# A change to a kernel

A Trainium2 kernel in Tile. Each change is traced through the code before it is run; then its result is given, and at the end why.

## The inputs

From the reference program:

~~~python
D_MODEL = 1024
BATCH = 1
SEQ = 1024
DEPTH = 2
CHUNK = 64
N_META = 16
Q_BLOCK = 128
D_MIX = D_MODEL
NORM_EPS = 1e-6
SUBLN_EPS = 1e-5
NEG = -1e30
FOX_HEADS = 4
FOX_HD = D_MODEL // 16
FOX_W = FOX_HEADS * FOX_HD
FORGET_BIAS_CENTER = 3.0
DIFF_HEADS = 4
DIFF_HD = D_MODEL // 16
DIFF_VD = 2 * DIFF_HD
DIFF_W = DIFF_HEADS * DIFF_VD
ALIBI_SLOPES = tuple(2.0 ** (-8.0 * (h + 1) / DIFF_HEADS) for h in range(DIFF_HEADS))
POOL_WINDOWS = (2, 4, 8, 16)
POOL_GROUPS = len(POOL_WINDOWS)
POOL_W = D_MIX - FOX_W - DIFF_W
POOL_GD = POOL_W // POOL_GROUPS
IN_SIZES = (FOX_W, FOX_W, FOX_W, FOX_W, FOX_HEADS,
            2 * DIFF_HEADS * DIFF_HD, 2 * DIFF_HEADS * DIFF_HD, DIFF_W, DIFF_W,
            POOL_W, POOL_W)
IN_DIM = sum(IN_SIZES)
IN_OFFSETS = tuple(int(o) for o in np.cumsum(IN_SIZES)[:-1])
kernel_name = 'hymba_fox_diff_pool_chunk_causal'
_drawn_inputs = setup_inputs
def setup_inputs(seed: int = 0) -> dict:
    key = jax.random.key(seed)
    ks = jax.random.split(key, 14)
    f32 = jnp.float32
    x = jax.random.normal(ks[0], (BATCH, SEQ, D_MODEL), f32)
    meta_tokens = jax.random.normal(ks[1], (N_META, D_MODEL), f32)
    norm_g = 1.0 + 0.02 * jax.random.normal(ks[2], (DEPTH, D_MODEL), f32)
    w_in = jax.random.normal(ks[3], (DEPTH, D_MODEL, IN_DIM), f32) * D_MODEL ** -0.5
    b_f = FORGET_BIAS_CENTER + 0.5 * jax.random.normal(ks[4], (DEPTH, FOX_HEADS), f32)
    lam_q1 = 0.1 * jax.random.normal(ks[5], (DEPTH, DIFF_HD), f32)
    lam_k1 = 0.1 * jax.random.normal(ks[6], (DEPTH, DIFF_HD), f32)
    lam_q2 = 0.1 * jax.random.normal(ks[7], (DEPTH, DIFF_HD), f32)
    lam_k2 = 0.1 * jax.random.normal(ks[8], (DEPTH, DIFF_HD), f32)
    subln_g = 1.0 + 0.02 * jax.random.normal(ks[9], (DEPTH, DIFF_VD), f32)
    w_pool = jax.random.normal(ks[10], (DEPTH, POOL_GROUPS, POOL_GD, POOL_GD), f32) * POOL_GD ** -0.5
    pool_scale = 1.0 + 0.1 * jax.random.normal(ks[11], (DEPTH, POOL_W), f32)
    w_out = jax.random.normal(ks[12], (DEPTH, D_MIX, D_MODEL), f32) * D_MIX ** -0.5
    final_g = 1.0 + 0.02 * jax.random.normal(ks[13], (D_MODEL,), f32)
    return {'x': x, 'meta_tokens': meta_tokens, 'norm_g': norm_g, 'w_in': w_in, 'b_f': b_f,
            'lam_q1': lam_q1, 'lam_k1': lam_k1, 'lam_q2': lam_q2, 'lam_k2': lam_k2,
            'subln_g': subln_g, 'w_pool': w_pool, 'pool_scale': pool_scale,
            'w_out': w_out, 'final_g': final_g}
def setup_inputs(seed=0):
    import zlib
    import numpy as np
    out = dict(_drawn_inputs(seed))
    spreads = {}
    factors = {'norm_g': 2.745, 'subln_g': 6.669, 'final_g': 2.739}
    for name, (base, spread) in spreads.items():
        noise = np.random.default_rng([zlib.crc32(name.encode()), seed]).standard_normal(out[name].shape)
        drawn = base * np.exp(spread * noise) if base else spread * noise
        out[name] = __import__('jax').numpy.asarray(drawn.astype(out[name].dtype))
    for name, factor in factors.items():
        out[name] = (out[name] * factor).astype(out[name].dtype)
    return out
~~~

## The kernel

This version passes the check below. Parts that the changes do not touch are left out, as marked.

~~~python
import math
from contextlib import ExitStack
import concourse.bass as bass
import concourse.tile as tile
from concourse import mybir
from concourse._compat import with_exitstack
F32 = mybir.dt.float32
F32R = mybir.dt.float32r
BF16 = mybir.dt.bfloat16
AF = mybir.ActivationFunctionType
ALU = mybir.AluOpType
D = 1024
S = 1024
META = 16
T = META + S
DEPTH = 2
# ... lines 17 to 20 left out
HP = 2000
EPS = 1e-6
SUB_EPS = 1e-5
SLOPES = (2.0 ** -2, 2.0 ** -4, 2.0 ** -6, 2.0 ** -8)
CHUNKS = ((0, 348), (348, 346), (694, 346))
V_CHUNKS = ((0, 400), (400, 384), (784, 256))
FQ, FK, FV, FZ, FG = 0, 256, 512, 768, 1024
DQ, DK, DV, DZ = 1028, 1540, 2052, 2564
PU, PZ = 3076, 3332
def _width_chunks(w):
    n = -(-w // 512)
    step = -(-w // n)
# ... lines 33 to 58 left out
):
    nc = tc.nc
    PS = bass.MemoryType.PSUM
    const = ctx.enter_context(tc.tile_pool(name="const", bufs=1))
    big = ctx.enter_context(tc.tile_pool(name="big", bufs=1))
    sb = ctx.enter_context(tc.tile_pool(name="sb", bufs=1))
    small = ctx.enter_context(tc.tile_pool(name="small", bufs=4))
    dram = ctx.enter_context(tc.tile_pool(name="dram", bufs=1, space=bass.MemoryType.DRAM))
    ps = ctx.enter_context(tc.tile_pool(name="ps", bufs=1, space=PS))
    uid = [0]
    def nm(s):
        uid[0] += 1
        return f"{s}_{uid[0]}"
    def row(s):
        return sb.tile([128, T], F32, tag="row", name=nm(s), bufs=8)
# ... lines 74 to 80 stand in the diff
        return small.tile([128, n], F32, tag=f"sm{n}", name=nm(s), bufs=24 if n == 1 else 6)
    def psP():
        return ps.tile([128, 512], F32, tag="P", name=nm("psP"), bufs=2)
    def psS():
        return ps.tile([128, 512], F32, tag="S", name=nm("psS"), bufs=3)
    def psT():
        return ps.tile([128, 512], F32, tag="T", name=nm("psT"), bufs=2)
    def psO():
        return ps.tile([128, 512], F32, tag="O", name=nm("psO"), bufs=1)
    def f32(ap):
        return ap.bitcast(F32)
    def mm(o, w, m, start, stop):
        nc.tensor.matmul(o, w, m, start=start, stop=stop)
    identf = const.tile([128, 128], F32, name="identf")
# ... lines 95 to 99 left out
    nc.vector.tensor_copy(idr, identf)
    nc.vector.tensor_copy(maskr, maskf[:, :128])
    dist = const.tile([128, T], F32, name="dist")
    nc.sync.dma_start(dist, c_dist)
    rcnt = const.tile([128, 2, 16], F32, name="rcnt")
# ... lines 105 to 114 stand in the diff
    nc.vector.memset(sub_eps, SUB_EPS)
    invw = const.tile([128, 2], F32, name="invw")
    for g in range(4):
        nc.vector.memset(invw[64 * (g % 2) : 64 * (g % 2) + 64, g // 2 : g // 2 + 1], 0.5 ** (g + 1))
    mix_d = dram.tile([8, 128, T], F32, name="mix_d")
    h_d = dram.tile([T, D], F32, name="h_d")
    c_d = dram.tile([DEPTH, 4, T], F32, name="c_d")
# ... lines 122 to 126 left out
        junk = sb.tile([128, D], BF16, tag="half", name=nm("junk"), bufs=4)[:np_]
        ss = sm("ss")[:np_]
        nc.scalar.activation(junk, t, AF.Square, accum_out=ss)
# ... lines 130 to 134 left out
    def split_psum(hi, lo, src):
        nc.scalar.activation(hi, src, AF.Copy)
        nc.vector.tensor_tensor(out=lo, in0=src, in1=f32(hi), op=ALU.subtract)
    def to_hnT(HT, hn, np_, col):
        nb = 4 if np_ == 128 else 8
        for g in range(8 // nb):
            pt = psT()
            for i in range(nb):
                k = nb * g + i
                nc.tensor.transpose(pt[:, i * np_ : (i + 1) * np_], hn[:, 128 * k : 128 * k + 128], identf[:np_, :np_])
# ... lines 145 to 151 stand in the diff
        wh = []
        for half in range(2):
            wr = sb.tile([128, 4, 128], F32, tag="wr", name=nm("wr"), bufs=3)
            nc.sync.dma_start(
                wr[:, :, :n],
                w_in[l, 512 * half : 512 * half + 512, off : off + n].rearrange("(k p) f -> p k f", p=128),
            )
            ws = sb.tile([128, 2, 4, 128], F32R, tag="ws", name=nm("ws"), bufs=3)
            nc.scalar.activation(ws[:, 0, :, :n], wr[:, :, :n], AF.Copy)
# ... lines 161 to 179 stand in the diff
        wr = wr.rearrange("p a b -> p (a b)")[:, :32].rearrange("p (k f) -> p k f", k=8)
        nc.sync.dma_start(wr, w_in[l, :, FG : FG + 4].rearrange("(k p) f -> p k f", p=128))
        nc.vector.tensor_copy(wg, zero.unsqueeze(1).to_broadcast([128, 8, 36]))
        nc.vector.tensor_copy(wg[:, :, 0:4], wr)
        nc.vector.tensor_tensor(out=wg[:, :, 32:36], in0=wr, in1=f32(wg[:, :, 0:4]), op=ALU.subtract)
# ... lines 185 to 191 stand in the diff
                mm(pt[:36, :n], wg[:, kk, :], HT[:, 1, kk, c0 : c0 + n], False, kk == 7)
# ... lines 193 to 198 stand in the diff
        nc.vector.scalar_tensor_tensor(out=na, in0=mn, scalar=2.0, in1=gx, op0=ALU.mult, op1=ALU.subtract)
        nc.scalar.activation(na, na, AF.Exp)
        nc.scalar.activation(na, na, AF.Ln, bias=1.0)
        nc.vector.tensor_tensor(out=na, in0=na, in1=mn, op=ALU.subtract)
        nc.vector.memset(gx, 1.0)
        nc.vector.tensor_tensor_scan(out=mn, data0=gx, data1=na, initial=0.0, op0=ALU.mult, op1=ALU.add)
        nc.sync.dma_start(c_d[l], mn)
    def unit_offsets(u):
        if u < 2:
            return FQ + 128 * u, FK + 128 * u, FV + 128 * u, FZ + 128 * u
# ... lines 209 to 231 stand in the diff
                v6 = v4.rearrange("p i (m s e) -> p i m s e", m=2, s=2)
                for m in range(2):
                    split_psum(v6[:, :, m, m, :], v6[:, :, m, 1 - m, :], src[:, :, m, :])
            else:
                split_psum(v4[:, :, 0:128], v4[:, :, 128:256], pv.rearrange("p (i e) -> p i e", i=k))
# ... lines 237 to 240 left out
            if fox:
                nc.vector.tensor_copy(VM, zero[:96].to_broadcast([96, 256]))
            for m in range(2 if fox else 1):
                n = 64 if fox else 128
                d, e = slice(192 * m, 192 * m + n), slice(64 * m, 64 * m + n)
                nc.scalar.activation(VM[:, d], pv[:, e], AF.Copy, scale=m96)
# ... lines 247 to 290 stand in the diff
        w = 16 if j < 0 else META + 128 * (j + 1)
        r = slice(64 * m, 64 * m + 64)
        q, c = st["Q"][max(j, 0) // 2]
        q = q[:, :, q0 - c : q0 - c + nq]
        K = st["K"][m]
        sc = -1.0 if st["fox"] else -SLOPES[st["u"] - 2]
        mx = sm("mx", 4)[:nq]
        chunks = _width_chunks(w)
        for i, (c0, n) in enumerate(chunks):
            pt = psS()[:nq, :n]
            last = i == len(chunks) - 1
            masked = last and st["fox"]
            mm(pt, q[:, m], K[:, c0 : c0 + n], True, False)
            mm(pt, q[r, 2], K[r, c0 : c0 + n], False, not masked)
            if masked:
                mm(pt[:, n - nq : n], idr[:, :nq], maskr[:, :nq], False, True)
            nc.vector.tensor_tensor_reduce(
                out=dst[:, c0 : c0 + n], in0=pt, in1=bias[:, c0 : c0 + n], scale=sc,
                scalar=3e38 if i == 0 else mx[:, i - 1 : i], op0=ALU.add, op1=ALU.min, accum_out=mx[:, i : i + 1])
        den = sm("den")[:nq]
        nc.scalar.activation(dst[:, :w], dst[:, :w], AF.Exp, scale=-1.0, bias=mx[:, len(chunks) - 1 : len(chunks)], accum_out=den)
# ... lines 312 to 440 stand in the diff
        full, up = slice(0, 128), slice(64, 128)
        a = row("wa")
        window(a, ut, 1, full)
        b = row("wb")
        if t == 0:
            window(b, a, 2, up)
            nc.scalar.activation(b[0:64], a[0:64], AF.Copy)
            s = b
        else:
            window(b, a, 2, full)
            window(a, b, 4, full)
            window(b, a, 8, up)
            nc.scalar.activation(b[0:64], a[0:64], AF.Copy)
            s = b
        hd = sm("hd", 16)
        nc.vector.tensor_tensor(out=hd, in0=s[:, :16], in1=rcnt[:, t, :], op=ALU.mult)
        nc.vector.tensor_tensor(out=hd, in0=hd, in1=ut[:, :16], op=ALU.subtract)
# ... lines 458 to 464 stand in the diff
        for i in range(2):
            nc.sync.dma_start(wp[64 * i : 64 * i + 64, 64 * i : 64 * i + 64], w_pool[l, 2 * t + i])
        wps = sb.tile([128, 2, 128], F32R, tag="wps", name=nm("wps"), bufs=1)
        nc.vector.tensor_copy(wps[:, 0], wp)
# ... lines 469 to 493 stand in the diff
            nc.sync.dma_start(lv[:, i], a[l].partition_broadcast(128))
        sums = sm("ls", 2)
        for i in range(2):
            nc.vector.scalar_tensor_tensor(
                out=lv[:, 2 * i], in0=lv[:, 2 * i], scalar=1.0, in1=lv[:, 2 * i + 1], op0=ALU.mult, op1=ALU.mult,
                accum_out=sums[:, i : i + 1])
        nc.scalar.activation(sums, sums, AF.Exp)
        li = 0.8 - 0.6 * math.exp(-0.3 * l)
        nl = small.tile([128, 1], F32, tag="nlam", name=nm("nlam"), bufs=2)
# ... lines 503 to 509 stand in the diff
            if k < 2:
                wr = kt("wo", F32)
            elif k < 4:
                if k == 2:
                    vv = sb.tile([128, 2, D], F32, tag="VV", name=nm("wo"), bufs=2)
                wr = vv[:, k - 2]
            else:
# ... lines 517 to 554 stand in the diff
                hns.append((res, np_, col))
# ... lines 556 to 590 stand in the diff
    import numpy as np
    p = np.arange(128)[:, None]
    c = np.arange(T)[None, :]
    dist = -np.abs(p - c + (T - 128)).astype(np.float32)
# ... lines 595 to 606 left out
def kernel(**inputs):
# ... lines 608 to 612 left out
    for name, a in [(n, inputs[n]) for n in _INS] + list(_tables().items()):
        a = _np.ascontiguousarray(a)
        arrays[f"in_{name}_dram"] = a
        args.append(nc.dram_tensor(f"in_{name}_dram", a.shape, mybir.dt.from_np(a.dtype), kind="ExternalInput").ap())
    args.append(nc.dram_tensor("out_0_dram", (1, S, D), F32, kind="ExternalOutput").ap())
# ... lines 618 to 621 left out
~~~

## The check

Each version is built for the chip and then run in the instruction-level simulator with its race detector on. The run must end, and the outputs must be finite and agree with the reference within bounds. A version can fail by a data race, a semaphore race, a deadlock, NaN or inf, wrong values, a read of memory that it has not written, or a refusal by the build. The simulator fills memory that was never written with NaN and refuses most reads of bytes that still belong to an earlier tile. Tile gives a tile its slot at its first write; tiles of one tag take their slots in the order in which the code first writes them, while other ready work may be reordered; a deadlock over slots is found when the kernel is built. The race detector takes semaphore waits and drains, with what follows from them, as order. Queue order serves between TensorE's matmuls and transposes, except in the row-tile case below; on another engine it does not order a compute instruction's write after an earlier compute instruction's read, whatever the distance. It also counts as data races, when nothing orders them, two engines on one PSUM bank and 32-partition quadrant, reads included; two matmuls from different row tiles of one tiling mode into one bank and quadrant; and two Pool instructions in which different Q7 cores both read or both write the same 16 partitions, the cores being counted from each operand's start partition. A wait on an engine's compute instruction covers its earlier compute instructions. Most reads of SBUF or PSUM bytes last written under another tensor's name are refused, padding included.

## Change 1, to the kernel above

~~~diff
--- before.py
+++ after.py
@@ -74,7 +74,7 @@
     def half_row(s):
         return sb.tile([128, 528], F32, tag="half", name=nm(s), bufs=4)
     def tmp(s):
-        return small.tile([128, 348], F32, tag="tmp", name=nm(s), bufs=4)
+        return small.tile([128, 348], F32, tag="tmp", name=nm(s), bufs=3)
     def kt(s, dt=F32R):
         return sb.tile([128, T], dt, tag="k", name=nm(s), bufs=4)
     def sm(s, n=1):
@@ -105,10 +105,12 @@
     nc.sync.dma_start(rcnt, c_cnt.rearrange("g p t -> p g t"))
     m96 = const.tile([96, 1], F32, name="m96")
     nc.sync.dma_start(m96, c_m96)
-    ones = const.tile([128, 128], F32, name="ones")
-    nc.vector.memset(ones, 1.0)
     zero = const.tile([128, 1], F32, name="zero")
     nc.vector.memset(zero, 0.0)
+    one = const.tile([128, 1], F32, name="one")
+    nc.vector.memset(one, 1.0)
+    onesr = const.tile([128, 128], F32R, name="onesr")
+    nc.vector.tensor_copy(onesr, one.to_broadcast([128, 128]))
     nhalf = const.tile([128, 1], F32, name="nhalf")
     nc.vector.memset(nhalf, -0.5)
     sub_eps = const.tile([128, 1], F32, name="sub_eps")
@@ -145,7 +147,7 @@
             src = pt[:, : nb * np_].rearrange("p (a b) -> p a b", a=nb)
             split_psum(HT[:, 0, nb * g : nb * g + nb, col : col + np_], HT[:, 1, nb * g : nb * g + nb, col : col + np_], src)
     def thrice(src, np_):
-        t = small.tile([128, 96], F32, tag="m3", name=nm("m3"), bufs=4)[:np_]
+        t = small.tile([128, 96], F32, tag="m3", name=nm("m3"), bufs=3)[:np_]
         nc.gpsimd.tensor_copy(t.rearrange("p (r c) -> p r c", r=3), src[:, 0:32].unsqueeze(1).to_broadcast([np_, 3, 32]))
         return t
     def load_w(l, off, n=128):
@@ -161,19 +163,67 @@
             nc.gpsimd.tensor_tensor(out=ws[:, 1, :, :n], in0=wr[:, :, :n], in1=f32(ws[:, 0, :, :n]), op=ALU.subtract)
             wh.append(ws)
         return wh
-    def proj(l, HT, off, evac, chunks=CHUNKS):
-        with tc.high_priority(HP):
-            wh = load_w(l, off)
-        for c0, n in chunks:
-            pt = psP()[:, :n]
-            for kk in range(8):
-                w = wh[kk // 4][:, :, kk % 4, :]
-                hi, lo = HT[:, 0, kk, c0 : c0 + n], HT[:, 1, kk, c0 : c0 + n]
-                mm(pt, w[:, 0, :], hi, kk == 0, False)
-                mm(pt, w[:, 0, :], lo, False, False)
-                mm(pt, w[:, 1, :], hi, False, kk == 7)
+    later = []
+    def defer(n, fn):
+        later.append([n, fn])
+    def tick():
+        for e in later:
+            e[0] -= 1
+        while later and later[0][0] <= 0:
+            later.pop(0)[1]()
+    class Stream:
+        def __init__(self, gen):
+            self.gen, self.spent, self.live = gen, 0.0, True
+        def step(self):
+            c = next(self.gen, None)
+            if c is None:
+                self.live = False
+                return
+            self.spent += c
+            tick()
+        def drain(self):
+            while self.live:
+                self.step()
+    def flush():
+        while later:
+            tick()
+    def interleave(steps, stream, total):
+        whole = sum(c for _, c, _ in steps)
+        done = 0.0
+        for fn, c, gate in steps:
+            while stream.live and (stream.spent < total * done / whole or (gate and not gate())):
+                stream.step()
+            fn()
+            done += c
+        stream.drain()
+    def proj_chunk(HT, wh, evac, c0, n):
+        pt = psP()[:, :n]
+        for kk in range(8):
+            w = wh[kk // 4][:, :, kk % 4, :]
+            hi, lo = HT[:, 0, kk, c0 : c0 + n], HT[:, 1, kk, c0 : c0 + n]
+            mm(pt, w[:, 0, :], hi, kk == 0, False)
+            mm(pt, w[:, 0, :], lo, False, False)
+            mm(pt, w[:, 1, :], hi, False, kk == 7)
+            if kk == 7:
+                with tc.high_priority(HP):
+                    evac(pt, c0, n)
+            if kk % 2:
+                yield 6 * (n / 2.4 + 2.5)
+    def projections(l, HT, items, wh=None):
+        def load(off):
             with tc.high_priority(HP):
-                evac(pt, c0, n)
+                return load_w(l, off)
+        nxt = wh or load(items[0][0])
+        for i, (off, evac, chunks, begin, end) in enumerate(items):
+            if begin:
+                begin()
+            wh, nxt = nxt, None
+            for c, (c0, n) in enumerate(chunks):
+                if c == 0 and i + 1 < len(items):
+                    nxt = load(items[i + 1][0])
+                yield from proj_chunk(HT, wh, evac, c0, n)
+            if end:
+                end()
     def forget_gates(l, HT):
         wg = sb.tile([128, 8, 36], F32R, tag="wr", name=nm("wg"), bufs=3)
         wr = sb.tile([128, 4, 128], F32, tag="wr", name=nm("wrg"), bufs=3)
@@ -185,7 +235,7 @@
         bf = small.tile([4, 1], F32, tag="bf", name=nm("bf"), bufs=2)
         nc.sync.dma_start(bf, b_f[l].rearrange("(f o) -> f o", o=1))
         gx = row("gx")[:4]
-        for c0, n in CHUNKS:
+        def chunk(c0, n):
             pt = psP()
             for kk in range(8):
                 mm(pt[:36, :n], wg[:, kk, :], HT[:, 0, kk, c0 : c0 + n], kk == 0, False)
@@ -193,6 +243,8 @@
             t = tmp("gt")[:4, :n]
             nc.scalar.activation(t, pt[32:36, :n], AF.Copy)
             nc.vector.scalar_tensor_tensor(out=gx[:, c0 : c0 + n], in0=pt[:4, :n], scalar=bf, in1=t, op0=ALU.add, op1=ALU.add)
+        return chunk, lambda: gate_sums(l, gx)
+    def gate_sums(l, gx):
         mn = row("mn")[:4]
         nc.vector.tensor_scalar(out=mn, in0=gx, scalar1=0.0, scalar2=None, op0=ALU.min)
         na = row("na")[:4]
@@ -209,23 +261,26 @@
         h = u - 2
         return DQ + 128 * h, DK + 128 * h, DV + 128 * h, DZ + 128 * h
     def silu2(dst, src, n):
-        t = tmp("th")[:, :n]
+        t = small.tile([128, 348], F32, tag="th", name=nm("th"), bufs=2)[:, :n]
         nc.scalar.activation(t, src, AF.Tanh, scale=0.5)
+        dst = t if dst is None else dst
         nc.vector.scalar_tensor_tensor(out=dst, in0=t, scalar=1.0, in1=src, op0=ALU.add, op1=ALU.mult)
+        return dst
     def proj_unit(l, HT, u):
         fox = u < 2
         oq, ok, ov, _ = unit_offsets(u)
         st = {}
-        VV = sb.tile([128, 8, 256], F32R, tag="VV", name=nm("VV"), bufs=2)
-        VM = sb.tile([96, 256], F32R, tag="VM", name=nm("VM"), bufs=2)
         def ev_v(pt, c0, n):
             vt = sb.tile([128, 400], F32, tag="vt", name=nm("vt"), bufs=2)
             nc.scalar.activation(vt[:, :n], pt, AF.Copy)
+            defer(3, lambda: v_tiles(vt, c0, n))
+        def v_tiles(vt, c0, n):
             b = 0 if c0 else META
             k0, k = (c0 + b - META) // 128, (n - b) // 128
             pv = psT()[:, : 128 * k]
             for i in range(k):
                 nc.tensor.transpose(pv[:, 128 * i : 128 * i + 128], vt[:, b + 128 * i : b + 128 * i + 128], identf)
+            VV, VM = st["VV"], st["VM"]
             v4 = VV[:, k0 : k0 + k, :]
             if fox:
                 src = pv.rearrange("p (i m e) -> p i m e", i=k, m=2)
@@ -247,44 +302,51 @@
                 nc.vector.scalar_tensor_tensor(
                     out=VM[64:96, d], in0=pv[64:96, e], scalar=m96[64:96], in1=f32(VM[64:96, d]),
                     op0=ALU.mult, op1=ALU.subtract)
-        proj(l, HT, ov, ev_v, V_CHUNKS)
-        st["VV"], st["VM"] = VV, VM
         scale = 0.125 if fox else 0.125 / SLOPES[u - 2]
-        rq = row("rq")
         def ev_q(pt, c0, n):
-            nc.scalar.activation(rq[:, c0 : c0 + n], pt, AF.Copy, scale=scale)
-        proj(l, HT, oq, ev_q)
+            nc.scalar.activation(st["rq"][:, c0 : c0 + n], pt, AF.Copy, scale=scale)
         Q = []
-        for jp in range(4):
+        def q_part(jp):
             c0 = META + 256 * jp if jp else 0
             n = META + 256 * jp + 256 - c0
             q = sb.tile([128, 3, 272], F32R, tag="q", name=nm("q"), bufs=4)[:, :, :n]
             for m in range(2):
                 r = slice(64 * m, 64 * m + 64)
                 o = slice(64 - 64 * m, 128 - 64 * m)
-                src = rq[r, c0 : c0 + n]
+                src = st["rq"][r, c0 : c0 + n]
                 nc.vector.tensor_copy(q[r, m], src)
                 nc.scalar.activation(q[o, m], src, AF.Copy)
                 nc.gpsimd.tensor_tensor(out=q[r, 2], in0=src, in1=f32(q[r, m]), op=ALU.subtract)
             Q.append((q, c0))
-        K = [kt("K0"), kt("K1")]
         def ev_k(pt, c0, n):
+            K = st["K"]
             for m in range(2):
                 r = slice(64 * m, 64 * m + 64)
                 o = slice(64 - 64 * m, 128 - 64 * m)
                 nc.scalar.activation(K[m][r, c0 : c0 + n], pt[r], AF.Copy)
                 nc.vector.tensor_tensor(out=K[m][o, c0 : c0 + n], in0=pt[r], in1=f32(K[m][r, c0 : c0 + n]), op=ALU.subtract)
-        proj(l, HT, ok, ev_k)
-        st.update(Q=Q, K=K, fox=fox, u=u, l=l)
-        return st
-    def proj_z(st, HT):
-        l = st["l"]
-        oz = unit_offsets(st["u"])[3]
-        sz = row("sz")
+        def begin(**kw):
+            def f():
+                for k, v in kw.items():
+                    st[k] = v()
+            return f
+        st.update(Q=Q, fox=fox, u=u, l=l)
+        items = [
+            (ov, ev_v, V_CHUNKS, begin(
+                VV=lambda: sb.tile([128, 8, 256], F32R, tag="VV", name=nm("VV"), bufs=2),
+                VM=lambda: sb.tile([96, 256], F32R, tag="VM", name=nm("VM"), bufs=2)), None),
+            (oq, ev_q, CHUNKS, begin(rq=lambda: row("rq")), lambda: [q_part(jp) for jp in range(4)]),
+            (ok, ev_k, CHUNKS, begin(K=lambda: [kt("K0"), kt("K1")]), None),
+        ]
+        return st, items
+    def gate_items(st):
+        def begin():
+            st["sz"] = row("sz")
         def ev_z(pt, c0, n):
-            silu2(sz[:, c0 : c0 + n], pt, n)
-        proj(l, HT, oz, ev_z)
-        st["sz"] = sz
+            silu2(st["sz"][:, c0 : c0 + n], pt, n)
+        def end():
+            st["zdone"] = True
+        return [(unit_offsets(st["u"])[3], ev_z, CHUNKS, begin, end)]
     def softmax_row(st, m, j, bias, dst):
         nq = 16 if j < 0 else 128
         q0 = 0 if j < 0 else META + 128 * j
@@ -312,129 +374,192 @@
         rd = sm("rd")[:nq]
         nc.vector.reciprocal(rd, den)
         return rd
-    def probs(st, m, j, cb, nlam):
-        nq = 16 if j < 0 else 128
-        w = 16 if j < 0 else META + 128 * (j + 1)
-        def fresh():
-            if j >= 0:
-                return row("p") if j > 3 else half_row("p")
-            t = small.tile([16, 32], F32, tag="pm", name=nm("pm"), bufs=4)
-            nc.vector.memset(t[:, 16:32], 0.0)
-            return t
-        if st["fox"]:
-            p = fresh()
-            rd = softmax_row(st, m, j, cb[m][:nq], p)
-            nc.vector.tensor_scalar(out=p[:, :w], in0=p[:, :w], scalar1=rd, scalar2=None, op0=ALU.mult)
-            return p
-        bias = dist[:, T - w : T] if j >= 0 else dist[:16, 912:928]
-        p0, p1 = fresh(), fresh()
-        r0 = softmax_row(st, 0, j, bias, p0)
-        r1 = softmax_row(st, 1, j, bias, p1)
-        n1 = sm("n1")[:nq]
-        nc.vector.tensor_tensor(out=n1, in0=r1, in1=nlam[:nq], op=ALU.mult)
-        nc.vector.tensor_scalar(out=p0[:, :w], in0=p0[:, :w], scalar1=r0, scalar2=None, op0=ALU.mult)
-        nc.vector.scalar_tensor_tensor(out=p0[:, :w], in0=p1[:, :w], scalar=n1, in1=p0[:, :w], op0=ALU.mult, op1=ALU.add)
-        return p0
-    def attend(st, m, jp, P, Pm):
-        fox = st["fox"]
-        b = 16 if Pm is not None else 0
+    def fresh(j):
+        if j >= 0:
+            return row("p") if j > 3 else half_row("p")
+        t = small.tile([16, 32], F32, tag="pm", name=nm("pm"), bufs=4)
+        nc.vector.memset(t[:, 16:32], 0.0)
+        return t
+    def task_steps(st, jp, m):
+        l, u, fox = st["l"], st["u"], st["fox"]
+        withm = l == 0 and jp == 0
+        b = 16 if withm else 0
         nq = 256 + b
-        O = psO()[:, :nq]
-        def meta_keys(start, stop):
+        lo = META + 256 * jp - b
+        hi = lo + nq
+        P, keep = {}, {}
+        def weights(j, i):
+            nq_ = 16 if j < 0 else 128
+            w = 16 if j < 0 else META + 128 * (j + 1)
+            if fox:
+                p = P[j] = fresh(j)
+                rd = softmax_row(st, m, j, st["cb"][m][:nq_], p)
+                nc.vector.tensor_scalar(out=p[:, :w], in0=p[:, :w], scalar1=rd, scalar2=None, op0=ALU.mult)
+                return
+            bias = dist[:, T - w : T] if j >= 0 else dist[:16, 912:928]
+            p = fresh(j)
+            rd = softmax_row(st, i, j, bias, p)
+            if i == 0:
+                nc.vector.tensor_scalar(out=p[:, :w], in0=p[:, :w], scalar1=rd, scalar2=None, op0=ALU.mult)
+                P[j] = p
+                return
+            n1 = sm("n1")[:nq_]
+            nc.vector.tensor_tensor(out=n1, in0=rd, in1=st["lam"][:nq_], op=ALU.mult)
+            p0 = P[j]
+            nc.vector.scalar_tensor_tensor(
+                out=p0[:, :w], in0=p[:, :w], scalar=n1, in1=p0[:, :w], op0=ALU.mult, op1=ALU.add)
+        def first():
+            if fox:
+                if "cb" not in st:
+                    st["cb"] = []
+                    for i in range(2):
+                        t = row("cb")
+                        nc.sync.dma_start(t, c_d[l, 2 * u + i].partition_broadcast(128))
+                        st["cb"].append(t)
+            elif "vr" not in st:
+                st["vr"] = row("vr")
+                st["gs"] = sm("gs")
+                sg = sm("sg")
+                nc.sync.dma_start(sg, subln_g[l].rearrange("(p o) -> p o", o=1))
+                li = 0.8 - 0.6 * math.exp(-0.3 * l)
+                nc.vector.tensor_scalar(out=st["gs"], in0=sg, scalar1=(1.0 - li) * 0.5, scalar2=None, op0=ALU.mult)
+        S = []
+        def add_s(j, i):
+            def fn():
+                first()
+                weights(j, i)
+            w = 16 if j < 0 else META + 128 * (j + 1)
+            S.append((fn, 2 * max(107, w / 2.4), None))
+        for j in ([-1] if withm else []) + [2 * jp, 2 * jp + 1]:
+            for i in range(1 if fox else 2):
+                add_s(j, i)
+        def meta_t():
             pt = psT()[:96, :nq]
             if b:
-                nc.tensor.transpose(pt[:, 0:16], thrice(Pm, 16), identf[:16, :16])
+                nc.tensor.transpose(pt[:, 0:16], thrice(P[-1], 16), identf[:16, :16])
             for i in range(2):
-                nc.tensor.transpose(pt[:, b + 128 * i : b + 128 * i + 128], thrice(P[i], 128), identf)
-            ptm = small.tile([96, 272], F32R, tag="ptm", name=nm("ptm"), bufs=2)[:, :nq]
+                nc.tensor.transpose(pt[:, b + 128 * i : b + 128 * i + 128], thrice(P[2 * jp + i], 128), identf)
+            ptm = keep["m"] = small.tile([96, 272], F32R, tag="ptm", name=nm("ptm"), bufs=2)[:, :nq]
             nc.scalar.activation(ptm, pt, AF.Copy)
             nc.vector.tensor_tensor(out=ptm[32:64], in0=pt[32:64], in1=f32(ptm[32:64]), op=ALU.subtract)
-            mm(O, st["VM"][:, 128 * m : 128 * m + 128] if fox else st["VM"][:, :128], ptm, start, stop)
-        if b:
-            meta_keys(True, False)
-        for g in range(jp + 1):
-            diag = g == jp
-            pt = psT()
-            for i in range(2):
-                c = META + 128 * (2 * g + i)
-                for a in range(2):
-                    if diag and i > a:
-                        continue
-                    o = 256 * i + (0 if diag and i else 128 * a)
-                    nc.tensor.transpose(pt[:, o : o + 128], P[a][:, c : c + 128], identf)
-            n = 384 if diag else 512
-            pp = sb.tile([128, 2, 512], F32R, tag="pp", name=nm("pp"), bufs=3)
-            split_psum(pp[:, 0, :n], pp[:, 1, :n], pt[:, :n])
-            for i in range(2):
-                k = 2 * g + i
-                o0 = b + (128 if diag and i else 0)
-                s0, s1 = 256 * i, 384 if diag and i else 256 * i + 256
-                oo = O[:, o0 : b + 256]
-                last = b > 0 and diag and i == 1
-                if fox:
-                    w = st["VV"][:, k, 128 * m : 128 * m + 128]
-                    mm(oo, w, pp[:, 0, s0:s1], k == 0 and not b, False)
-                    mm(oo, w, pp[:, 1, s0:s1], False, last)
-                else:
-                    w = st["VV"][:, k, :]
-                    mm(oo, w[:, :128], pp[:, 0, s0:s1], k == 0 and not b, False)
-                    mm(oo, w[:, :128], pp[:, 1, s0:s1], False, False)
-                    mm(oo, w[:, 128:], pp[:, 0, s0:s1], False, last)
-        if not b:
-            meta_keys(False, True)
-        return O
-    def attn_unit(st, lam):
-        l, u, fox, sz = st["l"], st["u"], st["fox"], st["sz"]
-        cb = None
-        if fox:
-            cb = []
-            for m in range(2):
-                t = row("cb")
-                nc.sync.dma_start(t, c_d[l, 2 * u + m].partition_broadcast(128))
-                cb.append(t)
-            e = u
+        def out_tile():
+            if "O" not in keep:
+                keep["O"] = psO()[:, :nq]
+            return keep["O"]
+        def meta_av():
+            O = out_tile()
+            mm(O, st["VM"][:, 128 * m : 128 * m + 128] if fox else st["VM"][:, :128], keep["m"], withm, not withm)
+        def block_t(g):
+            def fn():
+                diag = g == jp
+                pt = psT()
+                for i in range(2):
+                    c = META + 128 * (2 * g + i)
+                    for a in range(2):
+                        if diag and i > a:
+                            continue
+                        o = 256 * i + (0 if diag and i else 128 * a)
+                        nc.tensor.transpose(pt[:, o : o + 128], P[2 * jp + a][:, c : c + 128], identf)
+                n = 384 if diag else 512
+                pp = keep[g] = sb.tile([128, 2, 512], F32R, tag="pp", name=nm("pp"), bufs=3)
+                split_psum(pp[:, 0, :n], pp[:, 1, :n], pt[:, :n])
+            return fn
+        def block_av(g):
+            def fn():
+                O = out_tile()
+                diag = g == jp
+                pp = keep[g]
+                for i in range(2):
+                    k = 2 * g + i
+                    o0 = b + (128 if diag and i else 0)
+                    s0, s1 = 256 * i, 384 if diag and i else 256 * i + 256
+                    oo = O[:, o0 : b + 256]
+                    last = withm and diag and i == 1
+                    start = k == 0 and not withm
+                    v = st["VV"][:, k, :]
+                    if fox:
+                        w = v[:, 128 * m : 128 * m + 128]
+                        mm(oo, w, pp[:, 0, s0:s1], start, False)
+                        mm(oo, w, pp[:, 1, s0:s1], False, last)
+                    else:
+                        mm(oo, v[:, :128], pp[:, 0, s0:s1], start, False)
+                        mm(oo, v[:, :128], pp[:, 1, s0:s1], False, False)
+                        mm(oo, v[:, 128:], pp[:, 0, s0:s1], False, last)
+            return fn
+        def finish():
+            O, sz = keep["O"], st["sz"]
+            if fox:
+                r = slice(64 * m, 64 * m + 64)
+                o = slice(64 - 64 * m, 128 - 64 * m)
+                t = tmp("fo")[:, :nq]
+                nc.scalar.activation(t[r], O[o], AF.Copy, scale=0.5)
+                nc.vector.scalar_tensor_tensor(out=t[r], in0=O[r], scalar=0.5, in1=t[r], op0=ALU.mult, op1=ALU.add)
+                nc.gpsimd.tensor_tensor(out=sz[r, lo:hi], in0=t[r], in1=sz[r, lo:hi], op=ALU.mult)
+                if m == 1 and jp == 3:
+                    c = 0 if l == 0 else META
+                    nc.sync.dma_start(mix_d[u, :, c:], sz[:, c:])
+                return
+            sq = tmp("sq")[:, :nq]
+            nc.scalar.activation(sq, O, AF.Square)
+            nc.vector.tensor_tensor(out=sz[:, lo:hi], in0=O, in1=sz[:, lo:hi], op=ALU.mult)
+            s2 = keep["s2"] = small.tile([128, 2, 272], F32R, tag="s2", name=nm("s2"), bufs=1)[:, :, :nq]
+            nc.vector.tensor_copy(s2[:, 0], sq)
+            nc.gpsimd.tensor_tensor(out=s2[:, 1], in0=sq, in1=f32(s2[:, 0]), op=ALU.subtract)
+        def sums():
+            pt = psT()[:, :nq]
+            mm(pt, onesr, keep["s2"][:, 0], True, False)
+            mm(pt, onesr, keep["s2"][:, 1], False, True)
+            nc.scalar.activation(st["vr"][:, lo:hi], pt, AF.Identity, scale=1.0 / 128, bias=sub_eps)
+            if u == 5 and jp == 2:
+                subln(st, 0 if l == 0 else META, hi)
+            elif u == 5 and jp == 3:
+                subln(st, lo, hi)
+            elif jp == 3:
+                subln(st, 0 if l == 0 else META, hi)
+        A = []
+        gate = lambda: st.get("zdone")
+        nav = 430 if fox else 640
+        if withm:
+            A += [(meta_t, 320, None), (block_t(0), 320, None), (meta_av, 120, None), (block_av(0), nav, None)]
         else:
-            e = u
-            vr = row("vr")
-            gs = sm("gs")
-            sg = sm("sg")
-            nc.sync.dma_start(sg, subln_g[l].rearrange("(p o) -> p o", o=1))
-            li = 0.8 - 0.6 * math.exp(-0.3 * l)
-            nc.vector.tensor_scalar(out=gs, in0=sg, scalar1=(1.0 - li) * 0.5, scalar2=None, op0=ALU.mult)
-        for jp in range(4):
-            withm = l == 0 and jp == 0
-            lo = 0 if withm else META + 256 * jp
-            hi = META + 256 * jp + 256
-            for m in range(2 if fox else 1):
-                Pm = probs(st, m, -1, cb, lam) if withm else None
-                P = [probs(st, m, 2 * jp + i, cb, lam) for i in range(2)]
-                O = attend(st, m, jp, P, Pm)
-                n = hi - lo
-                if fox:
-                    r = slice(64 * m, 64 * m + 64)
-                    o = slice(64 - 64 * m, 128 - 64 * m)
-                    t = tmp("fo")[:, :n]
-                    nc.scalar.activation(t[r], O[o], AF.Copy, scale=0.5)
-                    nc.vector.scalar_tensor_tensor(out=t[r], in0=O[r], scalar=0.5, in1=t[r], op0=ALU.mult, op1=ALU.add)
-                    nc.gpsimd.tensor_tensor(out=sz[r, lo:hi], in0=t[r], in1=sz[r, lo:hi], op=ALU.mult)
-                else:
-                    sq = tmp("sq")[:, :n]
-                    nc.scalar.activation(sq, O, AF.Square)
-                    nc.vector.tensor_tensor(out=sz[:, lo:hi], in0=O, in1=sz[:, lo:hi], op=ALU.mult)
-                    pt = psT()[:, :n]
-                    mm(pt, ones, sq, True, True)
-                    nc.scalar.activation(vr[:, lo:hi], pt, AF.Identity, scale=1.0 / 128, bias=sub_eps)
-        lo = 0 if l == 0 else META
+            A.append((block_t(0), 430, None))
+            for g in range(jp + 1):
+                A.append((block_t(g + 1), 430, None) if g < jp else (meta_t, 215, None))
+                A.append((block_av(g), nav, None))
+            A.append((meta_av, 107, None))
+        fn = A[-1][0]
+        A[-1] = (lambda: (fn(), finish()), A[-1][1], gate)
         if not fox:
-            nc.scalar.activation(vr[:, lo:], vr[:, lo:], AF.Ln)
-            nc.scalar.activation(vr[:, lo:], vr[:, lo:], AF.Exp, scale=-0.5)
-            nc.vector.scalar_tensor_tensor(out=sz[:, lo:], in0=sz[:, lo:], scalar=gs, in1=vr[:, lo:], op0=ALU.mult, op1=ALU.mult)
-        nc.sync.dma_start(mix_d[e, :, lo:], sz[:, lo:])
-    def pooling(l, HT, t):
-        ut = row("ut")
+            A.append((sums, 215, None))
+        return S, A
+    def subln(st, lo, hi):
+        vr, sz, u = st["vr"], st["sz"], st["u"]
+        nc.scalar.activation(vr[:, lo:hi], vr[:, lo:hi], AF.Ln)
+        nc.scalar.activation(vr[:, lo:hi], vr[:, lo:hi], AF.Exp, scale=-0.5)
+        nc.vector.scalar_tensor_tensor(
+            out=sz[:, lo:hi], in0=sz[:, lo:hi], scalar=st["gs"], in1=vr[:, lo:hi], op0=ALU.mult, op1=ALU.mult)
+        if u < 5:
+            nc.sync.dma_start(mix_d[u, :, lo:hi], sz[:, lo:hi])
+    def merge(a, s):
+        out, rest = list(s[:2]), list(s[2:])
+        for i, e in enumerate(a):
+            out.append(e)
+            while rest and (len(s) - 2 - len(rest)) * len(a) < (i + 1) * (len(s) - 2):
+                out.append(rest.pop(0))
+        return out + rest
+    def unit_steps(st, tail):
+        tasks = [(jp, m) for jp in range(4) for m in range(2 if st["fox"] else 1)]
+        steps = []
+        for jp, m in tasks:
+            S, A = task_steps(st, jp, m)
+            steps += merge(tail, S)
+            tail = A
+        return steps, tail
+    def pool_item(l, t, ut, done):
         def ev_u(pt, c0, n):
             nc.scalar.activation(ut[:, c0 : c0 + n], pt, AF.Copy)
-        proj(l, HT, PU + 128 * t, ev_u)
+        return (PU + 128 * t, ev_u, CHUNKS, None, done)
+    def pooling(l, t, ut):
         def window(dst, src, sh, r):
             nc.gpsimd.tensor_copy(dst[r, 0:sh], src[r, 0:sh])
             nc.gpsimd.tensor_tensor(out=dst[r, sh:], in0=src[r, sh:], in1=src[r, : T - sh], op=ALU.add)
@@ -458,7 +583,6 @@
         nc.vector.scalar_tensor_tensor(
             out=ut[:, 16:], in0=s[:, 16:], scalar=invw[:, t : t + 1], in1=ut[:, 16:], op0=ALU.mult, op1=ALU.subtract)
         nc.vector.tensor_copy(ut[:, :16], hd)
-        return ut
     def pool_mix(l, t, ut):
         wp = tmp("wp")[:, :128]
         nc.vector.memset(wp, 0.0)
@@ -469,25 +593,27 @@
         nc.vector.tensor_tensor(out=wps[:, 1], in0=wp, in1=f32(wps[:, 0]), op=ALU.subtract)
         sc = sm("sc")
         nc.sync.dma_start(sc, pool_scale[l, 128 * t : 128 * t + 128].rearrange("(p o) -> p o", o=1))
-        for c0, n in CHUNKS:
-            pp = sb.tile([128, 2, 512], F32R, tag="pp", name=nm("pu"), bufs=3)[:, :, :n]
-            nc.scalar.activation(pp[:, 0], ut[:, c0 : c0 + n], AF.Copy)
-            nc.vector.tensor_tensor(out=pp[:, 1], in0=ut[:, c0 : c0 + n], in1=f32(pp[:, 0]), op=ALU.subtract)
+        def mix(c0, n, pp):
             pt = psP()[:, :n]
             mm(pt, wps[:, 0], pp[:, 0], True, False)
             mm(pt, wps[:, 0], pp[:, 1], False, False)
             mm(pt, wps[:, 1], pp[:, 0], False, True)
             nc.vector.tensor_scalar(out=ut[:, c0 : c0 + n], in0=pt, scalar1=sc, scalar2=0.5, op0=ALU.mult, op1=ALU.mult)
-        nc.sync.dma_start(mix_d[6 + t], ut)
-    def pool_gate(l, HT, t):
+            if c0 + n == T:
+                nc.sync.dma_start(mix_d[6 + t], ut)
+        for i, (c0, n) in enumerate(CHUNKS):
+            pp = sb.tile([128, 2, 512], F32R, tag="pp", name=nm("pu"), bufs=3)[:, :, :n]
+            nc.scalar.activation(pp[:, 0], ut[:, c0 : c0 + n], AF.Copy)
+            nc.vector.tensor_tensor(out=pp[:, 1], in0=ut[:, c0 : c0 + n], in1=f32(pp[:, 0]), op=ALU.subtract)
+            defer(3 + 2 * i, lambda c0=c0, n=n, pp=pp: mix(c0, n, pp))
+    def pool_gate(l, t):
         def ev_z(pt, c0, n):
-            y = tmp("y")[:, :n]
+            y = sb.tile([128, 400], F32, tag="vt", name=nm("y"), bufs=2)[:, :n]
             nc.sync.dma_start(y, mix_d[6 + t, :, c0 : c0 + n])
-            z = tmp("z")[:, :n]
-            silu2(z, pt, n)
+            z = silu2(None, pt, n)
             nc.gpsimd.tensor_tensor(out=y, in0=y, in1=z, op=ALU.mult)
             nc.sync.dma_start(mix_d[6 + t, :, c0 : c0 + n], y)
-        proj(l, HT, PZ + 128 * t, ev_z)
+        return (PZ + 128 * t, ev_z, CHUNKS, None, None)
     def lam_neg(l):
         lv = tmp("lv")[:, :256].rearrange("p (a b) -> p a b", a=4)
         for i, a in enumerate((lam_q1, lam_k1, lam_q2, lam_k2)):
@@ -503,7 +629,7 @@
         nc.vector.scalar_tensor_tensor(
             out=nl, in0=sums[:, 1:2], scalar=-li, in1=sums[:, 0:1], op0=ALU.add, op1=ALU.subtract)
         return nl
-    def out_proj(l, HT):
+    def out_proj(l, HT, sz5, hns):
         WO = HT
         raw = []
         for k in range(8):
@@ -517,38 +643,45 @@
                 wr = row("wo")
             raw.append(wr)
             nc.sync.dma_start(wr[:, :D], w_out[l, 128 * k : 128 * k + 128, :])
-        for k in range(8):
+        order = (0, 1, 2, 3, 4, 6, 7, 5)
+        for k in order:
             wr = raw[k]
             nc.scalar.activation(WO[:, 0, k, :D], wr[:, :D], AF.Copy)
             nc.vector.tensor_tensor(out=WO[:, 1, k, :D], in0=wr[:, :D], in1=f32(WO[:, 0, k, :D]), op=ALU.subtract)
-        hns = []
         g = load_g(norm_g[l + 1] if l + 1 < DEPTH else final_g)
+        def piece(m, i, src):
+            nc.scalar.activation(m[:, 0, i], src, AF.Copy)
+            nc.gpsimd.tensor_tensor(out=m[:, 1, i], in0=src, in1=f32(m[:, 0, i]), op=ALU.subtract)
         for j in range(-1 if l == 0 else 0, NJ):
             np_ = 16 if j < 0 else 128
             col = 0 if j < 0 else META + 128 * j
             with tc.high_priority(HP):
                 mr = row("mr")[:, : 8 * np_].rearrange("p (e t) -> p e t", e=8)
-                nc.sync.dma_start(mr, mix_d[:, :, col : col + np_].rearrange("e p t -> p e t"))
-                ms = []
-                for e in range(0, 8, 4):
-                    m = sb.tile([128, 2, 4, 128], F32R, tag="pp", name=nm("ms"), bufs=3)[:, :, :, :np_]
-                    nc.scalar.activation(m[:, 0], mr[:, e : e + 4], AF.Copy)
-                    nc.gpsimd.tensor_tensor(out=m[:, 1], in0=mr[:, e : e + 4], in1=f32(m[:, 0]), op=ALU.subtract)
-                    ms.append(m)
+                nc.sync.dma_start(mr[:, :5], mix_d[:5, :, col : col + np_].rearrange("e p t -> p e t"))
+                nc.sync.dma_start(mr[:, 5:7], mix_d[6:, :, col : col + np_].rearrange("e p t -> p e t"))
+                ms = [sb.tile([128, 2, 4, 128], F32R, tag="pp", name=nm("ms"), bufs=3)[:, :, :, :np_] for _ in range(2)]
+                piece(ms[0], slice(0, 4), mr[:, 0:4])
+                piece(ms[1], slice(0, 3), mr[:, 4:7])
             res = (kt("res", F32) if l == 0 and j < 3 else row("res"))[:np_, :D]
             if l == 0:
                 nc.sync.dma_start(res, meta_tokens if j < 0 else x[0, 128 * j : 128 * j + 128, :])
             else:
                 nc.sync.dma_start(res, h_d[col : col + np_, :])
-            for hf in range(2):
-                pt = psP()[:np_]
-                cs = slice(512 * hf, 512 * hf + 512)
-                for k in range(8):
-                    m = ms[k // 4][:, :, k % 4, :]
-                    mm(pt, m[:, 0], WO[:, 0, k, cs], k == 0, False)
-                    mm(pt, m[:, 0], WO[:, 1, k, cs], False, False)
-                    mm(pt, m[:, 1], WO[:, 0, k, cs], False, k == 7)
-                nc.vector.tensor_tensor(out=res[:, cs], in0=pt, in1=res[:, cs], op=ALU.add)
+            pts = [psP()[:np_] for _ in range(2)]
+            for part in (range(7), range(7, 8)):
+                for hf in range(2):
+                    cs = slice(512 * hf, 512 * hf + 512)
+                    for i in part:
+                        m, k = ms[i // 4][:, :, i % 4, :], order[i]
+                        mm(pts[hf], m[:, 0], WO[:, 0, k, cs], i == 0, False)
+                        mm(pts[hf], m[:, 0], WO[:, 1, k, cs], False, False)
+                        mm(pts[hf], m[:, 1], WO[:, 0, k, cs], False, i == 7)
+                        yield 3 * 216
+                    if 7 in part:
+                        nc.vector.tensor_tensor(out=res[:, cs], in0=pts[hf], in1=res[:, cs], op=ALU.add)
+                if 0 in part:
+                    with tc.high_priority(HP):
+                        piece(ms[1], 3, sz5[:, col : col + np_])
             if l + 1 < DEPTH:
                 nc.sync.dma_start(h_d[col : col + np_, :], res)
                 rms(res, np_, g)
@@ -556,35 +689,63 @@
             else:
                 rms(res, np_, g)
                 nc.sync.dma_start(out[0, 128 * j : 128 * j + 128, :], res)
-        return hns
+    ctx.enter_context(tc.manual_schedule(engines={mybir.EngineType.PE}))
+    HT = big.tile([128, 2, 8, T], F32R, name="HT")
     g = load_g(norm_g[0])
-    HT = big.tile([128, 2, 8, T], F32R, tag="big", name=nm("HT"))
+    hns = []
     for j in range(-1, NJ):
         np_ = 16 if j < 0 else 128
         col = 0 if j < 0 else META + 128 * j
         xt = row("x")[:np_, :D]
         nc.sync.dma_start(xt, meta_tokens if j < 0 else x[0, 128 * j : 128 * j + 128, :])
         rms(xt, np_, g)
-        to_hnT(HT, xt, np_, col)
+        hns.append((xt, np_, col))
+    tile_ns = 3 * T / 2.4 * 8
     for l in range(DEPTH):
-        if l:
-            for hn, np_, col in hns:
-                to_hnT(HT, hn, np_, col)
-        forget_gates(l, HT)
+        fg_chunk, fg_end = forget_gates(l, HT)
+        uts = [row("ut") for _ in range(2)]
+        pu = [pool_item(l, t, uts[t], lambda t=t: pooling(l, t, uts[t])) for t in range(2)]
+        with tc.high_priority(HP):
+            wh = load_w(l, pu[0][0])
+        todo = []
+        for c, (c0, n) in enumerate(CHUNKS):
+            todo.append((lambda c0=c0, n=n: fg_chunk(c0, n)))
+            todo.append((lambda c0=c0, n=n: [None for _ in proj_chunk(HT, wh, pu[0][1], c0, n)]))
+        after = {3: 1, 4: 1, 6: 1, 7: 1}
+        for i, (hn, np_, col) in enumerate(hns):
+            to_hnT(HT, hn, np_, col)
+            for _ in range(after.get(i, 0)):
+                todo.pop(0)()
+        while todo:
+            todo.pop(0)()
+        fg_end()
+        pu[0][4]()
         lam = lam_neg(l)
-        uts = [pooling(l, HT, t) for t in range(2)]
-        st = proj_unit(l, HT, 0)
-        for t in range(2):
-            pool_mix(l, t, uts[t])
+        st, items = proj_unit(l, HT, 0)
+        items = [pu[1]] + items
+        items[-1] = (*items[-1][:4], lambda: [pool_mix(l, t, uts[t]) for t in range(2)])
+        Stream(projections(l, HT, items)).drain()
+        tail = []
         for u in range(6):
-            proj_z(st, HT)
-            attn_unit(st, lam)
+            st["lam"] = lam
+            steps, tail = unit_steps(st, tail)
+            items = gate_items(st)
             if u < 5:
-                st = proj_unit(l, HT, u + 1)
+                st, more = proj_unit(l, HT, u + 1)
+                items += more
             else:
-                for t in range(2):
-                    pool_gate(l, HT, t)
-        hns = out_proj(l, HT)
+                items += [pool_gate(l, t) for t in range(2)]
+            interleave(steps, Stream(projections(l, HT, items)), len(items) * tile_ns)
+        flush()
+        hns = []
+        op = Stream(out_proj(l, HT, st["sz"], hns))
+        half = len(tail) // 2
+        for i, (fn, c, gate) in enumerate(tail):
+            fn()
+            for _ in range(2 if i >= half else 0):
+                if op.spent < 13.5 * 3 * 216:
+                    op.step()
+        op.drain()
 _INS = ("x", "meta_tokens", "norm_g", "w_in", "b_f", "lam_q1", "lam_k1", "lam_q2", "lam_k2",
         "subln_g", "w_pool", "pool_scale", "w_out", "final_g")
 def _tables():
~~~

### Trace

1. Hunks in order.
 - `tmp` goes from 4 to 3 slots.
 - `ones` is replaced by `one` and `onesr` (F32R).
 - `m3` goes from 4 to 3 slots.
 - `proj` becomes the generators `proj_chunk` and `projections`, with `later`/`defer`/`tick`, `Stream` and `interleave` (tags P, wr, ws).
 - `forget_gates` is split into `chunk` and `gate_sums` (tags row, tmp, P).
 - `silu2` gets tag `th`, 2 slots.
 - `proj_unit` returns items, and its V transposes are deferred (tags vt, T, VV, VM, q, k).
 - `attend` and `attn_unit` become `task_steps`, `subln`, `merge` and `unit_steps` (tags row, half, pp, ptm, T, O, new `s2`).
 - `pool_mix` defers its matmuls (tags pp, wps, P). `pool_gate` uses tag `vt`.
 - `out_proj` becomes a generator that reads tile 5 from `sz5` in SBUF.
 - The main body fixes PE to code order with `manual_schedule(engines={mybir.EngineType.PE})`.

2. Constants. `one` is written by memset, then `tensor_copy(onesr, ...)` writes all 128 columns under its own name before `sums` reads it. Both operands of `mm(pt, onesr, keep["s2"][:, 0], ...)` are F32R, and both halves of `s2` are written in `finish`, one of them by Pool from SBUF operands. Pool never touches PSUM here. This closes.

3. Space. Per partition: `tmp` -1392, `m3` -384, `th` +2784, `s2` +2176, `one` +4. `onesr` replaces `ones` at equal size. The sum is +3188 bytes. The total cannot be formed because some tiles stand in lines left out, so nothing is claimed from it. PSUM stays at 2+3+2+1 = 8 banks.

4. Start of a layer. Nine `x` rows go through 8 row slots. The ninth needs the first two released, since `g` holds a row slot as well, and that happens at the first two `to_hnT`, which PE reaches with no need of the ninth. After i=3, HT holds columns to 400 and `fg_chunk(0,348)` reads to 348. After i=6 it holds 784 and the gates read to 694. The chunks from 694 run after all nine. No unwritten read arises.

5. End of a layer. The tail of u=5 has 11 entries, so `half` is 5. Entries 5 to 10 give at most 12 `op.step` calls, and `spent < 13.5 * 3 * 216` would allow no more than 14. `range(7)` over two halves is 14 yields, so `piece(ms[1], 3, sz5...)` is traced after `sums` and its `subln`. Does `ms` starve on pp? When `op` first runs, block 2 and block 3 of the tail hold two slots and `ms[0]` takes the third. `ms[1]` needs `block_av(2)`, which is entry 6. The PE steps before that entry use only i=0 and 1, hence only `ms[0]`. This closes.

6. Rows there: `sz`, `vr`, P[6] and P[7] leave four slots for the raw weights. `g` and then `mr` follow when the first two raw weights in row slots have been converted, which needs no later PE work. `res` for j<3 uses four `k` slots. This fits.

7. Psum tag P with deferred work: a deferred `mix` is traced between two steps of a chunk and takes the second slot, while the earlier chunk is already evacuated. This closes.

8. Now tag pp with `pool_mix`. It runs as the `end` of the K item. For each t it writes three pp tiles at once: `nc.scalar.activation(pp[:, 0], ...)` for three chunks. The matmuls that release them are `defer(3 + 2 * i, ...)`. Both t are called back to back, so six pp tiles are written in code order through 3 slots. `later` holds counts 3,5,7,3,5,7. The generator ends right after `end()`, and `step` returns without a tick when `c is None`. All six mixes therefore wait for ticks of the next stream, inside the interleave of u=0.

9. `tick` pops only from the front. Tick 3 runs mix t0a, tick 5 t0b, and tick 7 t0c with all three of t1. The first `block_t(0)` of u=0 writes the seventh pp tile. Its slot needs four earlier ones released, t1a among them, hence tick 7. Does PE reach `block_av(0)`, which reads that tile, before tick 7?

10. Layer 0, u=0. For jp=0 with `withm`, A is `meta_t`, `block_t(0)`, `meta_av`, `block_av(0)`, and the last is gated by `zdone`. The gate drives the stream through three chunks of 4 steps, about 12 ticks, before `fn()`. `meta_av` uses `ptm`, not pp. `meta_t` and `block_t(0)` take the two T banks, and no third T tile is needed before tick 7. Layer 0 survives through the gate.

11. Layer 1, u=0. `withm` is false, so A is `block_t(0)` 430, `meta_t` 215, `block_av(0)` 430, `meta_av` 107. Only `A[-1]`, the `meta_av`, has the gate, and `block_av(0)` has none. The steps begin: two S of task (0,0), two S of task (0,1), then these A entries, since `merge` puts `s[:2]` first and no rest remains.

12. Numbers. S of one m over j=0..7 costs 214+226.7+333.3+440+546.7+653.3+760+866.7 = 4040.7, twice 8081.3. A costs 1182, 2042, 2902 and 3762 for jp 0 to 3. The last A goes to the next tail, so the sum is 2·(1182+2042+2902)+3762 = 16014. `whole` is about 24095. `total` is 4·10400 = 41600. The ratio is 1.7265.

13. Before `block_av(0)`, `done` is 2·440.7+430+215 = 1526.3 and the target is 2635. One step costs 6·(348/2.4+2.5) = 885. Three steps spend 2655 and stop the while. So 3 ticks, hence only mix t0a, come before `block_av(0)` on PE. Seven would be needed, so rounding cannot change this.

14. The cycle: PE is kept in code order by `manual_schedule`, so mix t0b and everything after it stands behind `block_av(0)`. `block_av(0)` waits for `split_psum(pp[:, 0, :n], ...)` into the seventh pp tile. That tile comes after t1b and t1c in the tag's first-write order. t1a takes t0a's slot, while t1b waits for t0b's, which only mix t0b releases. Could another order of ACT or DVE help? No, because the tag's first writes keep code order and the missing release is a PE instruction. `wps` with `bufs=1` ties the same knot: t1's `wps` needs all three t0 mixes.

15. Other units: their pp tiles come only from `block_t`, at most one block ahead of its `block_av`, so 3 slots suffice. The deferred `v_tiles` take a T bank and complete without pp.

16. Weighing: no race or unwritten read was found in the printed parts. The slot cycle in layer 1, u=0, lies in fixed PE order and does not depend on timing. It should be met while the kernel is scheduled, before any simulation. The remaining doubt is the exact behaviour of `manual_schedule`. The forecast is a deadlock over the pp slots.

Verdict before the run: it deadlocks (chance of passing: 14 in 100).

### Result

The version deadlocked.

~~~text
DeadlockException: Deadlock detected!
Tile wps_1693_8243 (needed by I-8244, InstTensorCopy from kernel.py::592) is waiting for a slot of tag 'wps' of pool 'sb' (bufs=1); all of that tag's slots are held by wps_1687_8225.
Tile ws_1713_8291 (needed by I-8292, InstActivation from kernel.py::162) is waiting for a slot of tag 'ws' of pool 'sb' (bufs=3); all of that tag's slots are held by ws_1706_8275, ws_1708_8280, ws_1711_8286.
Tile wr_1845_8838 (needed by I-8839, InstDMACopy from kernel.py::157) is waiting for a slot of tag 'wr' of pool 'sb' (bufs=3); all of that tag's slots are held by wr_1712_8289, wr_1750_8470, wr_1752_8475.
Tile pu_1696_8251 (needed by I-8252, InstActivation from kernel.py::606) is waiting for a slot of tag 'pp' of pool 'sb' (bufs=3); all of that tag's slots are held by pu_1690_8233, pu_1691_8236, pu_1695_8248.
If the tiles on a line above must be live at the same time, raise bufs= for their tag or give some of them another tag.
  line 779, in kernel: with tile.TileContext(nc, schedule_with_timeline_sim=True) as tc:
~~~

## Trying a fix

Steps 8 to 14 found this fault: `pu_1696` is t1b, waiting while `pu_1690` (t0b), `pu_1691` (t0c) and `pu_1695` (t1a) hold tag `pp`. `wps_1693` waits behind `wps_1687`, step 14's second knot. The pending mixes must be traced before unit 0's attention.

~~~diff
--- before.py
+++ after.py
@@ -726,4 +726,5 @@
         items[-1] = (*items[-1][:4], lambda: [pool_mix(l, t, uts[t]) for t in range(2)])
         Stream(projections(l, HT, items)).drain()
+        flush()
         tail = []
         for u in range(6):
~~~

The flush traces all six mixes, t0 before t1, ahead of every attention step of u=0. Each mix releases its `pp` tile, and the third releases `wps_1687`, without needing a later PE instruction. No tile or byte is added, and two `P` banks suffice because each result is evacuated. The rest of layer 1 could still hide a tight `row` count, up to eight live tiles, or a race that scheduling never let the simulator reach. Chance of passing: 77 in 100.

The patched version passed the check.

The run confirms that tracing all pending mixes before the attention of u=0 removes the deadlock; nothing was run on a chip. The patch cures the fault for the check. "The pending mixes must be traced" there is too strong: the seventh `pp` tile needs only t0's three and t1a released before `block_av(0)`. Given up, in both layers, is the mixes' spacing between later stream steps. Another place is `pool_mix`, deferring its `pp` writes too.

## Why change 1 failed

The rule that decides is that tiles of one tag are first written in code order. It comes from the stated check, and with PE held to code order it leaves the seventh `pp` tile no way past the pooling tiles.

Before the change, `pool_mix` traced each chunk's matmuls right after its `pp` writes, so no later `pp` tile stood ahead of them in code order. PE was also not yet held to code order by `manual_schedule`.

On a chip. The build stops while the instructions are being ordered, so no program exists and nothing reaches a chip.

The trace in hindsight. The forecast before change 1's run was right, and steps 8 to 14 decided it. One remark goes too far: step 14 says that `wps` with `bufs=1` "ties the same knot". Neither `block_av(0)` nor the `pp` writes read `wps`. With enough `pp` slots PE would pass `block_av(0)` and run t0's three mixes, and t1's `wps` could then be written, so its wait follows from the `pp` cycle. The try's "second knot" repeats the remark. The patched version keeps `wps` at `bufs=1` and passes.

The doubt about `manual_schedule` is settled so far as the build found a cycle with the mixes held back and none once they are traced earlier. The message names neither the layer nor the PE instruction, so those rest on the count. That layer 0 escapes through the `zdone` gate was not run separately, since the patched version flushes in both layers. Step 3 formed no total, because some tiles are left out. Its +3188 bytes counts the data alone: slots are padded to 32 bytes per partition, so the real change differs a little.

To carry over. When consumers are deferred by a tick count while their tiles are written at once, and one engine is held to code order, count the tiles per tag against `bufs`. Then count the ticks that pass before that engine first needs a later tile of the tag, in each layer's step order.
